# A change to a kernel

A Trainium2 kernel in raw Bass. Each change is traced through the code before it is run; then its result is given, and at the end why.

## The inputs

From the reference program:

~~~python
D_MODEL = 1024
BATCH = 1
SEQ = 512
DEPTH = 1
HEAD_DIM = 64
H_NSA = 4
H_DIL = 6
H_SB = 6
DIL_PAIRS = ((128, 1), (512, 4), (2048, 16))
N_DIL_GROUPS = len(DIL_PAIRS)
H_PER_DIL = H_DIL // N_DIL_GROUPS
CMP_LEN = 32
CMP_STRIDE = 16
CMP_HIDDEN = 128
SEL_BLOCK = 64
SEL_TOPK = 16
WIN_NSA = 512
Q_BLOCK = 128
D_FF = 4 * D_MODEL
N_SOFTMAX_HEADS = H_NSA + H_DIL
RMS_EPS = 1e-6
NEG_INF = -1e30
FORCE_BONUS = 1e4
NSA_Q_W = H_NSA * HEAD_DIM
NSA_KV_W = 6 * HEAD_DIM
NSA_GATE_W = 3 * H_NSA
DIL_W = 3 * H_DIL * HEAD_DIM
SB_W = 3 * H_SB * HEAD_DIM
D_PROJ = NSA_Q_W + NSA_KV_W + NSA_GATE_W + DIL_W + SB_W
PROJ_SPLITS = (NSA_Q_W, NSA_Q_W + NSA_KV_W, NSA_Q_W + NSA_KV_W + NSA_GATE_W,
               NSA_Q_W + NSA_KV_W + NSA_GATE_W + DIL_W)
D_CAT = (H_NSA + H_PER_DIL + H_SB) * HEAD_DIM
DEPTH_2 = 2
CHUNK = 64
N_MIXERS = 2
RWKV_HEAD = 64
RWKV_HEADS = D_MODEL // RWKV_HEAD
DECAY_LORA = 64
AAA_LORA = 64
MV_LORA = 32
GATE_LORA = 160
GN_EPS = 64e-5
CONV_WIDTH = 31
def setup_inputs(seed=0):
    out = dict(first_inputs(seed))
    for name, value in second_inputs(seed + 1).items():
        if name != "x":
            out[name + "_2"] = value
    return out
def setup_inputs(seed=0):
    import zlib
    import numpy as np
    out = dict(_drawn_inputs(seed))
    spreads = {}
    factors = {'norm_mix': 3.493,
     'qk_gain_nsa': 8.0,
     'qk_gain_dil': 8.0,
     'cmp_pe': 2.995,
     'mem_norm_g_2': 8.0,
     'norm_xattn_g_2': 8.0,
     'rwkv_w1_2': 3.434,
     'rwkv_w2_2': 3.43,
     'rwkv_ln_g_2': 3.316,
     'rwkv_ln_b_2': 8.0,
     'conv_b_in_2': 7.59,
     'conv_dw_b_2': 4.285,
     'conv_ln_g_2': 2.875,
     'conv_ln_b_2': 8.0,
     'conv_b_out_2': 5.16}
    for name, (base, spread) in spreads.items():
        noise = np.random.default_rng([zlib.crc32(name.encode()), seed]).standard_normal(out[name].shape)
        drawn = base * np.exp(spread * noise) if base else spread * noise
        out[name] = jnp.asarray(drawn.astype(out[name].dtype))
    for name, factor in factors.items():
        out[name] = (out[name] * factor).astype(out[name].dtype)
    return out
~~~

## The kernel

This version passes the check below. Parts that the changes do not touch are left out, as marked.

~~~python
from contextlib import ExitStack
import numpy as np
import concourse.bass as bass
from concourse import mybir
F32 = mybir.dt.float32
F32R = mybir.dt.float32r
ACT = mybir.ActivationFunctionType
ALU = mybir.AluOpType
AX = mybir.AxisListType
P = 128
T = 512
D = 1024
KD = D // P
HD = 64
NB = T // P
# ... lines 16 to 43 left out
WIDE = 66
# ... lines 45 to 68 left out
        self.k, self.at = k, start
# ... lines 70 to 81 left out
        self.chunk = 0
        self.first = self.limit = 0
# ... lines 84 to 122 left out
class Start:
# ... lines 124 to 139 left out
    def sync(self, sp):
        k = self.k
        for m in range(KD):
            sp.dma_start(k.x[:, m, :], self.a["x"][:, m, :]).then_inc(self.landed[m].sem, 16)
            if m % 2:
                n = m // 2
                sp.dma_start(k.raw[:, n, :], k.wall[k.first + n]).then_inc(self.slots[n].sem, 16)
    def tensor(self, pe):
        pe.wait_ge(self.made.sem, self.made(2 + len(self.EPS)))
    def scalar(self, act):
# ... lines 150 to 154 left out
        for m in range(KD):
            act.wait_ge(self.landed[m].sem, self.landed[m](16))
            act.activation(self.hs.hi[:, m, :], k.x[:, m, :], ACT.Copy, scale=k.vec("norm_mix", m)).then_inc(hi.sem, 1)
# ... lines 158 to 160 left out
            if m in (1, 3):
                n = m // 2
                act.wait_ge(self.slots[n].sem, self.slots[n](16))
                act.activation(k.w.hi[:, n, :], k.raw[:, n, :], ACT.Copy).then_inc(self.hi.sem, 1)
# ... lines 165 to 187 left out
    def gpsimd(self, g):
        k = self.k
        sq, ac, hi, lo = self.marks
        for m in range(KD):
# ... lines 192 to 194 left out
            else:
                g.wait_ge(ac.sem, ac(m))
                g.tensor_tensor(k.squares[:, :], k.squares[:, :], self.sq[:, m % 2, :], ALU.add).then_inc(ac.sem, 1)
# ... lines 198 to 203 left out
    k.first, k.limit = k.chunk, k.chunk + n_chunks
# ... lines 205 to 223 left out
class Linear:
# ... lines 225 to 239 left out
        self.chunk, self.c0 = k.chunk, k.chunk - k.first
# ... lines 241 to 274 left out
    def tensor(self, pe):
# ... lines 276 to 279 left out
        def sums(out, n, q, c, first, last):
# ... lines 281 to 336 left out
    def packed_tile(self, pe, m, out):
        kt, src, width = self.kt, self.src, self.width
        used, lo_r = self.marks[0], self.marks[3]
        for q in range(kt):
            n, place = divmod(m * kt + q, 8)
# ... lines 342 to 354 left out
    def split_hi(self, e, i, n):
# ... lines 356 to 360 left out
        e.activation(self.w.hi[:, s, :], self.raw[:, s, :], ACT.Copy).then_inc(hi_r.sem, 1)
# ... lines 362 to 367 left out
        used, through = self.marks[0], (m + 1) * self.kt
# ... lines 369 to 436 left out
def run(k, *stages):
    with k.nc.Block() as block:
        @block.sync
        def _(sp):
# ... lines 441 to 443 left out
        def _(pe):
# ... lines 445 to 447 left out
        def _(act):
# ... lines 449 to 451 left out
        def _(g):
# ... lines 453 to 455 left out
        def _(v):
# ... lines 457 to 464 left out
def copy_out(k, out, scale=1.0, width=T):
    used, free = k.marks("chunk_used", "bank_free")
    def act(e, i, j):
        e.wait_ge(used.sem, used(i * 4 + (j + 1)))
        e.activation(dyn(out, i * 4 + j)[:, 0:width], k.ps[:, j, 0:width], ACT.Copy, scale=scale).then_inc(free.sem, 1)
    return act
class ClosingTile:
# ... lines 472 to 474 left out
        self.k, self.last = k, last
# ... lines 476 to 479 left out
    def side(self, pe, h, after):
        k, last, m = self.k, self.last, KD - 1
# ... lines 482 to 484 left out
        for q in range(kt):
            n, place = divmod(m * kt + q, 8)
# ... lines 487 to 499 left out
    def sums(self, pe, h):
# ... lines 501 to 512 left out
    def tile(self, pe):
        k, last = self.k, self.last
        pe.wait_ge(last.evicted.sem, last.evicted(KD - 4 + RING))
        self.side(pe, 0, {})
        pe.wait_ge(last.added.sem, last.added(KD - 1))
        for b in range(4):
            pe.matmul(k.ps[:, 4 + b, 0:1], k.squares[:, b * P:(b + 1) * P], k.ones[:, 0:1], start=True, stop=False)
        pe.wait_ge(last.evicted.sem, last.evicted(KD - 1 + RING))
# ... lines 521 to 523 left out
    def squares(self, act):
        k, (product, added, squared, summed, root, inverse, spread) = self.k, self.closing
        act.wait_ge(self.last.added.sem, self.last.added(KD - 2))
        for h in range(2):
            act.wait_ge(added.sem, added(h + 1))
            act.activation(self.last.squared[:, 1, self.SIDES[h]], k.x[:, KD - 1, self.SIDES[h]], ACT.Square).then_inc(squared.sem, 1)
# ... lines 530 to 532 left out
    def evict(self, v, h):
# ... lines 534 to 536 left out
        else:
            used = self.last.marks[0]
            v.wait_ge(used.sem, used(KD * self.last.kt // 8))
        x = self.k.x[:, KD - 1, self.SIDES[h]]
        v.tensor_tensor(x, x, self.k.ps[:, 3 - h, self.SIDES[h]], ALU.add).then_inc(added.sem, 1)
# ... lines 542 to 554 left out
def residual(k, kt, src, tmp, per=1, bias=None, squares=True, gain=None, feed=None, early=None, bank=0, ready=None, prev=None,
# ... lines 556 to 582 left out
    def act(e, i, j):
# ... lines 584 to 594 left out
        e.activation(ahead.hi[:, m, :], k.x[:, m, :], ACT.Copy, scale=k.vec(gain, m)).then_inc(hi_r.sem, 1)
        e.activation(sqt[:, m % 2, :], k.x[:, m, :], ACT.Square).then_inc(sq.sem, 1)
    def pool(e, i, j):
# ... lines 598 to 603 left out
        else:
            e.wait_ge(ac.sem, ac(m))
            e.tensor_tensor(k.squares[:, :], k.squares[:, :], sqt[:, m % 2, :], ALU.add).then_inc(ac.sem, 1)
# ... lines 607 to 616 left out
class Projection:
# ... lines 618 to 625 left out
        self.sp, self.at, self.gw, self.valid = tile("sb_sp", 2, 1280), tile("sb_at", 2, 1280), tile("gates_w", KD, 12), \
# ... lines 627 to 633 left out
        for names, count in ((("gate_w_loaded",), 32), (("normed", "gate_sums"), KD), (("gates_made", "gates_masked"), 1),
                             (("transposed", "transposed_out"), 3),
                             (("z_ready", "softplus_log", "softplus_raw", "softplus_ready", "log_weights", "weights_raw",
                               "weights_ready"), n), (("softplus_steps",), 2 * n), (("sb_out", "sb_out_taken", "sb_out_hi"), self.H)):
            k.advance(count, *names)
    def linear(self, hs, ready):
        return Linear(self.k, N_PROJ, KD, hs, act=self.in_scalar, vector=self.in_vector, pool=self.in_pool,
                      fill=self.in_tensor, unroll=True, norm=True, ready=ready)
    def wait(self, e, name, n):
        e.wait_ge(self.s[name].sem, self.s[name](n))
    def done(self, ins, name, n=1):
        ins.then_inc(self.s[name].sem, n)
# ... lines 646 to 653 left out
        h, part = self.step(t)
# ... lines 655 to 673 left out
        h, part = self.step(t)
# ... lines 675 to 698 left out
        h, part = self.step(t)
# ... lines 700 to 704 left out
        h, part = self.step(4 * i + j)
# ... lines 706 to 746 left out
    def place(self, u):
        return 4 * (u // 4) + self.order(u // 4).index(u)
# ... lines 749 to 766 left out
    def accumulate(self, pe, u):
        k, (h, kb) = self.k, self.sticks[u]
        self.wait(pe, "softplus_ready", u + 1)
        mm = pe.matmul(k.ps[:, self.bank(u), 0:T - kb * P], k.negtri, self.cut(self.sp, u, T - kb * P), start=False,
                       stop=(kb == 3), skip_group_check=True)
        for later in range(kb + 1, 4):
            mm = pe.matmul(k.ps[:, self.bank(u), (later - kb) * P:T - kb * P], k.negones[:, :],
                           self.cut(self.sp, 4 * h + 3 - later, T - later * P), start=False, stop=(later == 3),
                           skip_group_check=True)
        self.done(mm, "log_weights")
    def values(self, pe, h):
        o = 64 * (h % 2)
        self.wait(pe, "weights_ready", 4 * h + 4)
        for kb in range(4):
            mm = pe.matmul(self.k.ps[o:o + 64, 4, kb * P:T], self.vt[:, kb, 4 + h // 2, o:o + 64],
                           self.cut(self.at, 4 * h + 3 - kb, T - kb * P), start=(kb == 0), stop=(kb == 3),
                           skip_group_check=True)
        self.done(mm, "sb_out")
    def absolutes(self, act, h):
        for u in self.order(h):
            w = T - self.sticks[u][1] * P
            self.wait(act, "z_ready", self.place(u) + 1)
# ... lines 789 to 792 left out
        for u in self.order(h):
            t = self.cut(self.sp, u, T - self.sticks[u][1] * P)
            self.wait(act, "softplus_steps", 4 * h + self.place(u) + 1)
# ... lines 796 to 833 left out
def prepare_mixers(k, a, pr, vt, far, kc, vc):
# ... lines 835 to 842 left out
    placed, w2_ld = k.sig("positions_loaded", "last_loaded")
    with k.tile("hn_sq", [P, 4, T], F32) as sq, k.tile("hn_rt", [P, 2, T], F32) as rt, \
# ... lines 845 to 849 left out
        def _(sp):
            c = CST["fan"]
            sp.dma_start(pos[:, :], a["cmp_pe"]).then_inc(placed.sem, 16)
# ... lines 853 to 857 left out
        def _(pe):
# ... lines 859 to 908 left out
        def _(act):
# ... lines 910 to 924 left out
            act.activation(hid_t[:, :, 0:N_CMP], k.ps[:, 3, 0:128].rearrange("p (c n) -> p c n", c=2)[:, :, 0:N_CMP],
                           ACT.Copy).then_inc(hc.sem, 1)
# ... lines 927 to 932 left out
        def _(v):
            v.wait_ge(placed.sem, placed(16))
            kv = pr[:, T_CMP, :].rearrange("p (n j) -> p j n", j=16)
            for half in range(2):
                v.tensor_tensor(raw[:, 16 * half:16 * half + 16, :], kv[:, :, half:half + N_CMP],
                                pos[:, 16 * half:16 * half + 16].unsqueeze(2).to_broadcast([P, 16, N_CMP]),
                                ALU.add).then_inc(raw_r.sem, 1)
# ... lines 940 to 959 left out
def softmax_mixers(k, pr, vt, gates, dist, dist_cmp, kc, vc, cat):
# ... lines 961 to 969 left out
    U = len(units)
# ... lines 971 to 973 left out
    part = Linear(k, KD, 3, Halves(cat.hi[:, 3:6, :], cat.lo[:, 3:6, :]), packed=True, unroll=True)
    added = part.marks[1]
    with k.tile("sm_p", [P, U - 4, T - P], F32) as p_even, k.tile("sm_pc", [P, 2, 4, 32], F32) as p_cmp, \
         k.tile("sm_st", [P, 2, 6, 32], F32) as st, nc.Block() as block:
        pt = vt[:, :, 4:7, :]
        NM, L, W, E, NMM, EL = range(6)
# ... lines 980 to 993 left out
        def _(sp):
            part.sync(sp)
        @block.tensor
        def _(pe):
# ... lines 998 to 1001 left out
            def scores(qb, u):
                g = qb * U + u
                qt, half, key = units[u][:3]
# ... lines 1005 to 1061 left out
        def _(v):
# ... lines 1063 to 1099 left out
            def taken(qb, n):
                m = 2 * qb + n
                part.wait_summed(v, m)
                v.tensor_tensor(k.x[:, m, :], k.x[:, m, :], k.ps[:, between(qb, n) % 4, :], ALU.add).then_inc(added.sem, 1)
            def sums(qb, i):
# ... lines 1105 to 1136 left out
        def _(act):
# ... lines 1138 to 1154 left out
            for qb in range(NB):
                for u in range(U):
# ... lines 1157 to 1162 left out
                    act.activation(pt[0:r, 0:nblk, g % 3, :], k.ps[0:r, 4 + g % 2, 0:nblk * P].rearrange(
                        "p (b t) -> p b t", b=nblk), ACT.Copy).then_inc(pt_r.sem, 1)
# ... lines 1165 to 1176 left out
        def _(gp):
# ... lines 1178 to 1195 left out
def first_block(k, a):
    nc = k.nc
    with ExitStack() as outer:
# ... lines 1199 to 1226 left out
        with nc.Block() as block:
            @block.vector
            def _(v):
# ... lines 1230 to 1238 left out
def mlp(k, room, hid, tmp, ready, early):
    half = F1 // P // 2
# ... lines 1241 to 1259 left out
        stages.append(Linear(k, half, KD, k.ahead, act=act, vector=vector, norm=(n == 0), bank=4, prev=KD,
                             ready=ready if n == 0 else None))
# ... lines 1262 to 1264 left out
        stages.append(residual(k, half, hid, tmp, per=2, squares=(n == 1), ready=made, prev=half, early=early if n else None))
    return stages
class Feed:
    def __init__(self, rec, i, whole, before=None):
        self.k, self.rec, self.i, self.whole, self.before = rec.k, rec, i, whole, before
# ... lines 1270 to 1273 left out
    def base(self, act, m):
# ... lines 1275 to 1279 left out
        act.activation(self.whole[:, m % self.n, :], rec.h[:, m, :], ACT.Copy, scale=rec.keep(self.i, m)).then_inc(based.sem, 1)
# ... lines 1281 to 1286 left out
    def rounded(self, act, m):
# ... lines 1288 to 1291 left out
        act.activation(self.rec.xs.hi[:, m, :], self.whole[:, m % self.n, :], ACT.Copy).then_inc(hi.sem, 1)
# ... lines 1293 to 1297 left out
class MixInputs:
# ... lines 1299 to 1345 left out
    def vector(self, v):
# ... lines 1347 to 1361 left out
        for m in range(KD):
# ... lines 1363 to 1365 left out
            for n, i in enumerate((1, 4, 5)):
# ... lines 1367 to 1369 left out
                rec.done(v.scalar_tensor_tensor(out, rec.h[:, m, 0:T - 1], k.vec("mu", 8 * i + m), out, ALU.mult, ALU.add),
# ... lines 1371 to 1375 left out
class Recurrence:
    C = 8
    L = 64
    ORDER = (0, 4, 1, 5, 2, 6, 3, 7)
    def __init__(self, k, a, low):
        self.k, self.a = k, a
        at = lambda kb: Arena(k, low + 1024 * kb)
        self.xs = at(32).split("xs", KD, T)
        self.h, self.vv = at(64).tile("h", KD, T), at(64).tile("vv", KD, T)
        self.RA, self.decay = at(80).tile("RA", 2, KD, T), at(80).tile("decay", KD, NB, P)
        self.K, self.first = at(112).tile("K", KD, T), at(112).tile("xm_first", KD, T)
# ... lines 1387 to 1397 left out
        self.E, self.Em, self.t0 = s.tile("E", 2, self.C, self.L + 1), s.tile("Em", 2, self.C, self.L + 1), at(172).tile("t0", T)
        s = at(151)
        self.outer, self.Ta = s.tile("outer", 2, 256), s.tile("Ta", 8, 32)
        self.bonus = s.tile("bonus_rows", T)
# ... lines 1402 to 1404 left out
        self.U, self.AX, self.PM = late.tile("U", 8, 64), late.tile("AX", 2, NB, P), late.tile("PM", 8, 320)
        self.KT, self.VT, self.GX = late.tile("KT", NB, P), late.tile("VT", NB, P), late.tile("GX", 2, NB, P)
        self.W, self.Q, self.S = late.tile("W", NB, 2, 64), late.tile("Q", NB, 2, 64), late.tile("S", self.C, 64)
        self.wide = late.tile("spread_late", D)
        self.turned = (self.q1, self.q2), (late.tile("blocks4", 32, 32), late.tile("blocks5", 32, 32))
        assert late.at <= low + 64 * 1024
        self.m = {n: k.marks(n) for n in (
            "lora_loaded", "lora_based", "lora_mixed", "mix_used", "lora_inner", "h_made", "constant_made",
            "heads_summed", "kk_root", "kk_inverse", "rate_sums", "rates", "rate_gains",
# ... lines 1414 to 1420 stand in the diff
        k.advance(3, "zeroed")
    def wait(self, e, name, n):
        e.wait_ge(self.m[name].sem, self.m[name](n))
    def done(self, ins, name, n=1):
        ins.then_inc(self.m[name].sem, n)
    def half(self, hh):
        return slice(64 * hh, 64 * hh + 64)
    def chunk(self, i):
        return slice(i * P, (i + 1) * P)
    def keep(self, i, m):
        return self.keeps[:, 8 * i + m:8 * i + m + 1]
    def load(self, e):
        for dst, src in ((self.lora_a[:, :, :], self.a["lora_a"]), (self.wb[:, :, :], self.a["lora_b"][:, 0:2, :]),
                         (self.spread[0:WIDE, :], self.a["consts"][0:WIDE, CST["spread"]:CST["spread"] + D])):
            self.done(e.dma_start(dst, src), "lora_loaded", 16)
    def build(self):
        k = self.k
        used, self.free = k.marks("chunk_used", "bank_free")
        self.feed_k = Feed(self, 2, self.first)
# ... lines 1440 to 1452 left out
    def sync(self, sp):
        sp.wait_ge(self.v_used.sem, self.v_used(KD))
        self.done(sp.dma_start(self.wide[0:WIDE, :], self.a["consts"][0:WIDE, CST["spread"]:CST["spread"] + D]),
# ... lines 1456 to 1474 left out
    def heads_sum(self, pe, m):
        pe.wait_ge(self.k_free.sem, self.k_free(m + 1 + RING))
        self.done(pe.matmul(self.k.ps[0:WIDE, 7, :], self.k.own(m), self.sq[:, m % 2, :], start=(m == 0),
                            stop=(m == KD - 1)), "heads_summed")
    def keys_tensor(self, pe, t):
        k, wait, done = self.k, self.wait, self.done
# ... lines 1481 to 1495 left out
        k, wait, done = self.k, self.wait, self.done
# ... lines 1497 to 1562 left out
        k, wait, done = self.k, self.wait, self.done
# ... lines 1564 to 1571 left out
        k, wait, done = self.k, self.wait, self.done
# ... lines 1573 to 1583 left out
        wait, done = self.wait, self.done
# ... lines 1585 to 1588 left out
        wait, done = self.wait, self.done
# ... lines 1590 to 1604 left out
        k, wait, done = self.k, self.wait, self.done
# ... lines 1606 to 1642 left out
        k, wait = self.k, self.wait
# ... lines 1644 to 1653 left out
    def gather(self, act, p):
        k = self.k
        blocks = self.q0 if p < 4 else self.q3
        at = slice(8 * (p % 4), 8 * (p % 4) + 8)
# ... lines 1658 to 1661 left out
        for g in range(4):
            s = slice(32 * g, 32 * g + 32)
            self.done(act.activation(blocks[s, :, at].rearrange("p t u -> p u t"),
                                     k.ps[s, 4:6, :].rearrange("p b (u t) -> p (b u) t", u=4)[:, :, s], ACT.Copy),
                      "gathered")
    def values_scalar(self, act, i, j):
        k, wait, done = self.k, self.wait, self.done
# ... lines 1669 to 1675 left out
        act.activation(self.vv[:, t, :], k.ps[:, j, :], ACT.Copy).then_inc(self.v_free.sem, 1)
        for p in ((1,), (3,), (4,), (6,), (), (), (), ())[t]:
            if p == 4:
                wait(act, "bonus_sums", KD)
                done(act.activation(self.bonus[0:WIDE, :], k.ps[0:WIDE, 7, :], ACT.Copy), "bonus_kept")
            self.gather(act, p)
    def solve_steps(self, v, batch):
        wait, done = self.wait, self.done
# ... lines 1684 to 1694 left out
        for s in range(31):
# ... lines 1696 to 1701 left out
            done(v.tensor_tensor(x[:, s + 1:32, 0:cols], x[:, s + 1:32, 0:cols], tmp, ALU.add), "solve")
# ... lines 1703 to 1707 left out
        turned, straight = self.turned[batch]
        done(v.transpose(turned[:, :, :], x[:, :, :]), "solve")
        done(v.transpose(straight[:, :, :], x[:, :, :].rearrange("p t s -> p s t")), "solve")
        yield
    def place(self, g, p):
        wait, done = self.wait, self.done
        wait(g, "solve", 67 * (p // 4) + 67)
        if p:
            wait(g, "solved", 2 * p)
        turned, straight = self.turned[p // 4]
        at = slice(8 * (p % 4), 8 * (p % 4) + 8)
        for b in range(4):
            s, o = slice(32 * b, 32 * b + 32), 32 * (b % 2)
            done(g.tensor_copy(self.Tt[s, :, o:o + 32], turned[s, :, at].rearrange("p t u -> p u t")), "placed")
        for b in (0, 2):
            s = slice(32 * b, 32 * b + 32)
            done(g.tensor_copy(self.Ta[s, :, :], straight[s, :, at].rearrange("p t u -> p u t")), "placed")
    def tokens_tensor(self, pe, p, first, last):
        k, wait, done = self.k, self.wait, self.done
        if first:
            pass
        elif p == 0:
            wait(pe, "gathered", 4 * KD)
            wait(pe, "bonus_kept", 1)
# ... lines 1732 to 1740 stand in the diff
            for i in range(NB):
                mm = pe.transpose(k.ps[:, 3 + n, self.chunk(i)], src[:, self.chunk(i)], k.ident)
            done(mm, "by_token")
    def tokens_scalar(self, act, p):
        k, wait, done = self.k, self.wait, self.done
        if p == 0:
# ... lines 1747 to 1749 left out
        for n in range(4):
            wait(act, "by_token", 4 * p + n + 1)
            sums = k.ps[:, 3 + n, :]
            if n == 0:
                out, sums = self.AX[:, :, :, 0:64], sums.rearrange("p (i h c) -> p h i c", i=NB, h=2)
            elif n == 1:
                out = self.PM[:, :, 0:64].rearrange("p (h i) c -> p h i c", h=2)
                sums = sums.rearrange("p (i h c) -> p h i c", i=NB, h=2)
            else:
                out, sums = (self.KT, self.VT)[n - 2][:, :, :], sums.rearrange("p (i t) -> p i t", i=NB)
            done(act.activation(out, sums, ACT.Copy), "by_token_taken")
    def product_bank(self, i, hh):
        return ((7, 0), (3, 4))[i // 2][hh]
    def products_tensor(self, pe, p, part):
        k, wait, done = self.k, self.wait, self.done
        if part == 0:
            if p:
                wait(pe, "solved_taken", 2 * p)
            wait(pe, "vec", 4 * p + 4)
        else:
            wait(pe, "by_token_taken", 4 * p + 2)
        for i in (2 * part, 2 * part + 1):
            for n, src in enumerate((self.rate, self.K)):
                for e, hh in ((0, 0), (1, 1), (1, 0), (0, 1)):
                    o, at = self.half(hh), slice(P * i + 64 * e, P * i + 64 * e + 64)
                    c = 256 * (i % 2) + 128 * n
                    mm = pe.matmul(k.ps[self.half(e), self.product_bank(i, hh), c:c + P], src[o, p, at],
                                   self.RA[o, :, p, at], start=True, stop=True)
        done(mm, "products")
    def masks_vector(self, v, p, part):
        k, wait, done = self.k, self.wait, self.done
        wait(v, "products", 2 * p + part + 1)
        for hh in range(2):
# ... lines 1783 to 1807 stand in the diff
        for q in range(8):
            for e in range(2):
                o = self.half(e)
                mm = pe.matmul(k.ps[o, 6, 256 + 32 * q:256 + 32 * q + 32], self.U[o, q, :], self.Tt[o, q, 32:64], start=True,
                               stop=True)
# ... lines 1813 to 1820 stand in the diff
                for e in range(2):
                    o = self.half(e)
                    mm = pe.matmul(k.ps[o, (7, 0)[part], c:c + P], self.Tt[o, NB * hh + i, :], self.AX[o, hh, i, :], start=True,
                                   stop=True)
        done(mm, "solved")
    def moves_tensor(self, pe, p, part):
        k, wait, done = self.k, self.wait, self.done
        wait(pe, "solved_taken", 2 * p + part + 1)
        for i in (2 * part, 2 * part + 1):
            for e, hh in ((0, 0), (1, 1), (1, 0), (0, 1)):
                o = self.half(e)
                mm = pe.matmul(k.ps[self.half(hh), 3 + e, self.chunk(i)], self.GX[o, hh, i, 0:64], self.PM[o, NB * hh + i, 0:P],
                               start=True, stop=True)
        if part:
            done(mm, "moves")
    def seeds_tensor(self, pe, p):
        k, wait = self.k, self.wait
        if p:
            wait(pe, "y_taken", p)
        for i in range(NB):
            for e, hh in ((0, 0), (1, 1), (1, 0), (0, 1)):
                if (i, e) != (NB - 1, 1):
                    o, h = self.half(e), self.half(hh)
                    pe.matmul(k.ps[h, 1 + e, 64 * i:64 * i + 64], self.KT[o, i, h], self.VT[o, i, h], start=(i == 0), stop=False,
                              skip_group_check=True)
        for i in range(NB):
            for e, hh in ((0, 0), (1, 1), (1, 0), (0, 1)):
                o, h = self.half(e), self.half(hh)
                pe.matmul(k.ps[h, 1 + e, 256 + 64 * i:256 + 64 * i + 64], self.VT[o, i, h], self.PM[o, NB * hh + i, 192:256],
                          start=False, stop=False, skip_group_check=True)
    def solved_seeds_tensor(self, pe, p):
        k, wait, done = self.k, self.wait, self.done
        for i in range(NB):
# ... lines 1854 to 1861 stand in the diff
                mm = pe.matmul(k.ps[h, 1 + e, 256 + 64 * i:256 + 64 * i + 64], self.GX[o, hh, i, 64:P],
                               self.PM[o, NB * hh + i, 64:P], start=False, stop=False, skip_group_check=True)
        done(mm, "state_seed")
# ... lines 1865 to 1871 stand in the diff
            mm = pe.matmul(k.ps[o, 1 + e, 64 * i:64 * i + 64], self.W[o, i, e, :], self.S[o, c, :], start=False, stop=True,
                           skip_group_check=True)
# ... lines 1874 to 1880 stand in the diff
                o = self.half(hh)
                mm = pe.matmul(k.ps[o, 1 + e, 256 + 64 * i:256 + 64 * i + 64], self.S[o, c, :], self.Q[o, i, e, :], start=False,
                               stop=True, skip_group_check=True)
        if last == self.C:
            done(mm, "y_sums")
    def state_vector(self, v, p, c):
        k, wait, done = self.k, self.wait, self.done
        i, e = c // 2, c % 2
        if c:
            wait(v, "state_sums", 6 * p + c)
        else:
            wait(v, "state_seed", p + 1)
        done(v.tensor_scalar(self.S[:, c + 1, :], k.ps[:, 1 + e, 64 * i:64 * i + 64], self.sm[:, p, c:c + 1], None, ALU.mult),
             "state_made")
    def moves_vector(self, v, p):
        k, wait, done = self.k, self.wait, self.done
        wait(v, "moves", p + 1)
# ... lines 1898 to 1906 stand in the diff
        wait(act, "zeroed", 3)
        sums = k.ps[:, 6, 0:256].rearrange("p (u t) -> p u t", u=8)
        for r in (32, 96):
            done(act.activation(self.U[r:r + 32, :, 0:32], sums[r:r + 32, :, :], ACT.Copy), "u32_taken")
    def ak_v_scalar(self, act, p):
        k, wait, done = self.k, self.wait, self.done
        wait(act, "ak_v", p + 1)
        done(act.activation(self.AX[:, :, :, 64:P], k.ps[:, 5, :].rearrange("p (h i t) -> p h i t", h=2, i=NB), ACT.Copy),
             "ak_v_taken")
    def t32_scalar(self, act, p):
        k, wait, done = self.k, self.wait, self.done
        wait(act, "t32", p + 1)
        sums = k.ps[:, 6, 256:512].rearrange("p (u t) -> p u t", u=8)
        for r in (0, 64):
            done(act.activation(self.Tt[r:r + 32, :, 32:64], sums[r:r + 32, :, :], ACT.Copy), "t32_taken")
    def solved_scalar(self, act, p):
        k, wait, done = self.k, self.wait, self.done
        for part in range(2):
            wait(act, "solved", 2 * p + part + 1)
            done(act.activation(self.GX[:, :, 2 * part:2 * part + 2, :],
                                k.ps[:, (7, 0)[part], :].rearrange("p (h i t) -> p h i t", h=2, i=2), ACT.Copy), "solved_taken")
    def y_scalar(self, act, p):
        k, wait, done = self.k, self.wait, self.done
        wait(act, "y_sums", p + 1)
        done(act.activation(self.RA[:, 0, p, :].rearrange("p (i e t) -> p e i t", i=NB, e=2),
# ... lines 1932 to 1972 stand in the diff
                    self.moves_tensor(pe, p, part)
                self.solved_seeds_tensor(pe, p)
    def scalar(self, act):
# ... lines 1976 to 1988 stand in the diff
        self.wait(g, "key_normed", KD)
        for t in (self.Tt, self.Ta):
            self.done(g.memset(t[:, :, :], 0.0), "zeroed")
        self.wait(g, "zeroed", 2)
        self.place(g, 0)
# ... lines 1994 to 2001 stand in the diff
        for _ in self.solve_steps(v, 0):
# ... lines 2003 to 2027 stand in the diff
        self.k, self.a, self.z, self.mem, self.sqm, self.ms = k, a, z, mem, sq, ms
        self.y, self.bonus, self.inner = recurrence.RA[:, 0], recurrence.vv, recurrence.inner_g
        self.wb, self.picks = room.tile("gwb", 2, D), room.tile("gpick", -(-(N_CONST - CST["pick"]) // 8) * 8)
        self.sqt, self.rtt = room.tile("gsq", 2, T), room.tile("grt", 2, T)
        self.marks = k.marks("gn_mean", "gn_centred", "gn_squared", "gn_summed", "gn_root", "gn_inverse", "gn_spread",
# ... lines 2033 to 2045 left out
    def sync(self, sp):
# ... lines 2047 to 2051 left out
        for n in range(2):
            sp.dma_start(k.raw[:, n, :], k.wall[k.first + n]).then_inc(self.slots[n].sem, 16)
        sp.dma_start(self.wb[:, :, :], a["lora_b"][:, 2:4, :]).then_inc(ld.sem, 16)
        for n in range(2, k.lead):
            if n >= RING:
                sp.wait_ge(lo_r.sem, lo_r(n - RING + 1))
            sp.dma_start(k.raw[:, n % RING, :], k.wall[k.first + n]).then_inc(self.slots[n % RING].sem, 16)
# ... lines 2059 to 2065 left out
    def tensor(self, pe):
        k, y, rows = self.k, self.y, WIDE
# ... lines 2068 to 2103 left out
    def scalar(self, act):
# ... lines 2105 to 2114 left out
        def split(n):
            act.wait_ge(self.slots[n].sem, self.slots[n].base + 16)
            act.activation(k.w.hi[:, n, :], k.raw[:, n, :], ACT.Copy).then_inc(hi_r.sem, 1)
# ... lines 2118 to 2132 left out
        for m in range(KD):
            act.wait_ge(normed.sem, normed(m + 1))
            act.activation(self.ms.hi[:, m, :], self.mem[:, m, :], ACT.Copy).then_inc(hi.sem, 1)
    def rounded(self, act, m):
        nd, zh = self.marks[10], self.marks[11]
        act.wait_ge(nd.sem, nd(m + 1))
        act.activation(self.z.hi[:, m, :], self.y[:, m, :], ACT.Copy).then_inc(zh.sem, 1)
    def gpsimd(self, g):
        k, squared = self.k, self.memory[0]
        hi_r, lo_r = self.splits
        for n in range(1, KD):
# ... lines 2144 to 2146 left out
            g.tensor_tensor(self.sqm[:, 0, :], self.sqm[:, 0, :], self.sqm[:, n, :], ALU.add).then_inc(self.added.sem, 1)
# ... lines 2148 to 2150 left out
    def vector(self, v):
# ... lines 2152 to 2154 left out
        for m in range(KD):
            v.wait_ge(me.sem, me(m + 1))
            v.scalar_tensor_tensor(y[:, m, :], k.ps[:, m % 2, :], -1.0 / 64, y[:, m, :], ALU.mult, ALU.add).then_inc(ce.sem, 1)
# ... lines 2158 to 2193 left out
class MemoryKeys:
# ... lines 2195 to 2198 left out
    def taken(self, act, bank, m):
        act.wait_ge(self.used.sem, self.used(m + 1))
        out = self.km[:, m, :] if m < KD else self.raw[:, m - KD, :]
        act.activation(out, self.k.ps[:, bank + m % 4, 0:MEM], ACT.Copy).then_inc(self.free.sem, 1)
    def turn(self, pe, t):
        k = self.k
        if t == 0:
            pe.wait_ge(self.free.sem, self.free(2 * KD + RING))
            for n in range(4):
                mb, half = n % 2, n // 2
# ... lines 2209 to 2218 left out
class Attention:
    U = 16
# ... lines 2221 to 2241 left out
        return Linear(k, KD, KD, k.ahead, vector=vector, act=act, fill=self.tensor_step, norm=True, bank=4, unroll=True,
                      ready=ready, prev=KD)
# ... lines 2244 to 2302 left out
    def scalar_step(self, act, t):
# ... lines 2304 to 2312 left out
        if n is not None:
# ... lines 2314 to 2317 left out
            act.activation(self.pt[:, h % 2, :, qb * P:(qb + 2) * P].rearrange("p m (u t) -> p u m t", u=2),
                           k.ps[:, 2, :].rearrange("p (u m t) -> p u m t", u=2, m=2), ACT.Copy).then_inc(te.sem, 1)
        n = self.result(t)
        if n is not None:
            act.wait_ge(po.sem, po(n + 1))
            act.activation(self.out.hi[:, n, :], k.ps[:, self.out_bank(n), :], ACT.Copy).then_inc(oh.sem, 1)
# ... lines 2324 to 2336 left out
class Conformer:
# ... lines 2338 to 2371 left out
    def inputs_vector(self, v, i, j):
# ... lines 2373 to 2380 left out
        v.scalar_tensor_tensor(u[:, f, TAPS - 1:], k.ps[:, 4 + j - 1, :], k.vec("cb_in", f), sg[:, f % 2, :],
                               ALU.add, ALU.mult).then_inc(self.free.sem, 2)
# ... lines 2383 to 2410 left out
    def inputs_scalar(self, act, i, j):
# ... lines 2412 to 2422 left out
        for t in range(PE_TAPS):
            act.activation(self.diag[:, f % 4, t, :], k.ident, ACT.Copy, scale=self.tap(f, t)).then_inc(self.dg.sem, 1)
# ... lines 2425 to 2433 left out
        mm = pe.matmul(self.k.ps[:, 0, :], self.k.ones[:, :], self.y[:, m, :], start=(m == 0), stop=(m == KD - 1))
# ... lines 2435 to 2439 left out
        mm = pe.matmul(self.k.ps[:, 1, :], self.k.ones[:, :], self.sq[:, m, :], start=(m == 0), stop=(m == KD - 1))
# ... lines 2441 to 2449 left out
    def memory_vector(self, v, i, j):
# ... lines 2451 to 2456 left out
        for m in range(KD):
            v.scalar_tensor_tensor(y[:, m, :], k.ps[:, 0, :], -1.0 / D, y[:, m, :], ALU.mult, ALU.add).then_inc(ce.sem, 1)
# ... lines 2459 to 2472 left out
    def memory_scalar(self, act, i, j):
# ... lines 2474 to 2485 left out
        if m == 15:
            for n in range(KD):
# ... lines 2488 to 2490 left out
                act.activation(self.out.hi[:, n, :], y[:, n, :], ACT.Copy).then_inc(hi.sem, 1)
def conv_ffn(k, layer, at, tmp, ready, gain=None, closing=False):
# ... lines 2493 to 2499 left out
    before = 0
    for part, FT in enumerate(FFN_PARTS):
        used, free, ub_r, cv, silu, hi, lo = k.marks("chunk_used", "bank_free", "ffn_copied", "ffn_conv", "ffn_silu",
                                                     "hidden_hi", "hidden_lo")
        def act(e, i, j, free=free, cv=cv, silu=silu, hi=hi):
            f = 2 * i + j // 2
            if j % 2:
# ... lines 2507 to 2509 left out
                e.activation(a_.hi[:, f, :], tm[:, f % 2, :], ACT.Copy).then_inc(hi.sem, 1)
# ... lines 2511 to 2592 left out
    at = lambda kb: Arena(k, low + 1024 * kb)
# ... lines 2594 to 2596 left out
    k.lead, k.first, k.limit = RING + AHEAD, k.chunk, k.n_chunks
# ... lines 2598 to 2644 left out
    k.ps = nc.alloc_psum_tensor("ps", [P, 8, 512], F32)
# ... lines 2646 to 2655 left out
def chunks(w):
    K, M = w.shape
# ... lines 2658 to 2661 left out
def stream(w):
    K, M = w.shape
    tiles = w.reshape(K // P, P, M // P, P).transpose(2, 0, 1, 3).reshape(-1, 8, P, P)
    return np.ascontiguousarray(tiles.transpose(0, 2, 1, 3)).reshape(-1, P, 1024)
def interleave(w, pairs):
    K = w.shape[0]
# ... lines 2668 to 2756 left out
~~~

## The check

Each version is built for the chip and then run in the instruction-level simulator with its race detector on. The run must end, and the outputs must be finite and agree with the reference within bounds. A version can fail by a data race, a semaphore race, a deadlock, NaN or inf, wrong values, a read of memory that it has not written, or a refusal by the build. The simulator fills memory that was never written with NaN and refuses most reads of bytes that still belong to an earlier tile. The race detector takes semaphore waits and drains, with what follows from them, as order. Queue order serves between TensorE's matmuls and transposes, except in the row-tile case below; on another engine it does not order a compute instruction's write after an earlier compute instruction's read, whatever the distance. It also counts as data races, when nothing orders them, two engines on one PSUM bank and 32-partition quadrant, reads included; two matmuls from different row tiles of one tiling mode into one bank and quadrant; and two Pool instructions in which different Q7 cores both read or both write the same 16 partitions, the cores being counted from each operand's start partition. A wait on an engine's compute instruction covers its earlier compute instructions. Most reads of SBUF or PSUM bytes last written under another tensor's name are refused, padding included.

## Change 1, to the kernel above

~~~diff
--- before.py
+++ after.py
@@ -1414,7 +1414,7 @@
             "decay_sums", "decays", "key_gained", "bonus_in", "bonus_sums", "bonus_kept", "spread_sums", "bonus_out",
             "cumulated", "grown", "spread", "key_normed", "vec", "small", "early_products", "gathered", "zeroed", "solve",
             "placed", "by_token", "by_token_taken", "products", "masked", "ak_v", "ak_v_taken", "u32", "u32_taken",
-            "t32", "t32_taken", "solved", "solved_taken", "moves", "moves_taken", "state_seed", "state_sums", "state_made",
+            "t32", "t32_taken", "solved", "solved_taken", "moves", "moves_taken", "reads_kept", "reads_made", "state_seed", "state_sums", "state_made",
             "y_sums", "y_taken", "spread_loaded")}
         k.advance(48, "lora_loaded")
         k.advance(KD, "spread")
@@ -1732,9 +1732,10 @@
             pe.wait_ge(self.v_free.sem, self.v_free(KD + RING))
             wait(pe, "vec", 4 * KD)
         else:
-            wait(pe, "moves_taken", 4 * p)
+            wait(pe, "moves_taken", 2 * p)
+            wait(pe, "reads_kept", p)
         if first == 2 and p:
-            wait(pe, "bonus_out", p)
+            wait(pe, "ak_v_taken", p)
             wait(pe, "t32_taken", 2 * p)
         for n in range(first, last):
             src = (self.RA[:, 1, p, :], self.rate[:, p, :], self.K[:, p, :], self.vv[:, p, :])[n]
@@ -1783,25 +1784,32 @@
             q = NB * hh + 2 * part
             done(v.tensor_tensor(self.PM[:, q:q + 2, 64:320], k.ps[:, self.product_bank(2 * part, hh), :].rearrange("p (u t) -> p u t", u=2),
                                  k.cst("m4", 512).rearrange("p (u t) -> p u t", u=2), ALU.mult), "masked")
-    def u32_tensor(self, pe, p):
+    def u32_tensor(self, pe, p, part):
         k, wait, done = self.k, self.wait, self.done
-        wait(pe, "placed", 6 * p + 6)
-        wait(pe, "zeroed", 3)
-        wait(pe, "masked", 4 * p + 4)
-        wait(pe, "by_token_taken", 4 * p + 4)
-        for q in range(8):
-            for e in range(2):
-                o = self.half(e)
-                mm = pe.matmul(k.ps[o, 6, 32 * q:32 * q + 32], self.PM[o, q, 128:192], self.Ta[o, q, :], start=True, stop=True)
-        done(mm, "u32")
-    def ak_v_tensor(self, pe, p):
+        if part == 0:
+            wait(pe, "placed", 6 * p + 6)
+            wait(pe, "zeroed", 3)
+            wait(pe, "by_token_taken", 4 * p + 4)
+        wait(pe, "masked", 4 * p + 2 * part + 2)
+        for hh in range(2):
+            for i in (2 * part, 2 * part + 1):
+                q = NB * hh + i
+                for e in range(2):
+                    o = self.half(e)
+                    mm = pe.matmul(k.ps[o, 6, 32 * q:32 * q + 32], self.PM[o, q, 128:192], self.Ta[o, q, :], start=True, stop=True)
+        if part:
+            done(mm, "u32")
+    def ak_v_tensor(self, pe, p, part):
         k, wait, done = self.k, self.wait, self.done
-        for q in range(8):
-            for e in range(2):
-                o = self.half(e)
-                mm = pe.matmul(k.ps[o, 5, 64 * q:64 * q + 64], self.PM[o, q, 256:320], self.VT[o, q % NB, self.half(q // NB)],
-                               start=True, stop=True)
-        done(mm, "ak_v")
+        for hh in range(2):
+            for i in (2 * part, 2 * part + 1):
+                q = NB * hh + i
+                for e in range(2):
+                    o = self.half(e)
+                    mm = pe.matmul(k.ps[o, 5, 64 * q:64 * q + 64], self.PM[o, q, 256:320], self.VT[o, i, self.half(hh)],
+                                   start=True, stop=True)
+        if part:
+            done(mm, "ak_v")
     def t32_tensor(self, pe, p):
         k, wait, done = self.k, self.wait, self.done
         wait(pe, "u32_taken", 2 * p + 2)
@@ -1813,8 +1821,11 @@
         done(mm, "t32")
     def solved_tensor(self, pe, p, part):
         k, wait, done = self.k, self.wait, self.done
-        wait(pe, "t32_taken", 2 * p + 2)
-        wait(pe, "ak_v_taken", p + 1)
+        if part == 0:
+            wait(pe, "t32_taken", 2 * p + 2)
+            wait(pe, "ak_v_taken", p + 1)
+        else:
+            wait(pe, "bonus_out", p + 1)
         for hh in range(2):
             for i in (2 * part, 2 * part + 1):
                 c = P * (2 * hh + i % 2)
@@ -1854,8 +1865,8 @@
             for e, hh in ((0, 0), (1, 1), (1, 0), (0, 1)):
                 if (i, e) != (NB - 1, 1):
                     o, h = self.half(e), self.half(hh)
-                    pe.matmul(k.ps[h, 1 + e, 64 * i:64 * i + 64], self.PM[o, NB * hh + i, 0:64], self.GX[o, hh, i, 64:P],
-                              start=False, stop=False, skip_group_check=True)
+                    mm = pe.matmul(k.ps[h, 1 + e, 64 * i:64 * i + 64], self.PM[o, NB * hh + i, 0:64], self.GX[o, hh, i, 64:P],
+                                   start=False, stop=False, skip_group_check=True)
         for i in range(NB):
             for e, hh in ((0, 0), (1, 1), (1, 0), (0, 1)):
                 o, h = self.half(e), self.half(hh)
@@ -1865,7 +1876,7 @@
     def state_tensor(self, pe, p, c):
         k, wait, done = self.k, self.wait, self.done
         i, e = c // 2, c % 2
-        wait(pe, "moves_taken", 4 * p + 4)
+        wait(pe, "moves_taken", 2 * p + 2)
         wait(pe, "state_made", 7 * p + c)
         for hh in range(2):
             o = self.half(hh)
@@ -1874,7 +1885,9 @@
         done(mm, "state_sums")
     def y_tensor(self, pe, p, first, last):
         k, wait, done = self.k, self.wait, self.done
-        wait(pe, "state_made", 7 * p + 7)
+        if first == 1:
+            wait(pe, "reads_made", p + 1)
+        wait(pe, "state_made", 7 * p + last - 1)
         for c in range(first, last):
             i, e = c // 2, c % 2
             for hh in range(2):
@@ -1898,9 +1911,17 @@
         eye = k.cst("eye", 64).unsqueeze(1).to_broadcast([P, NB, 64])
         for e in range(2):
             sums = k.ps[:, 3 + e, :].rearrange("p (i t) -> p i t", i=NB)
-            r = self.RA[:, 0, p, :].rearrange("p (i e t) -> p i e t", i=NB, e=2)[:, :, e, :]
             done(v.tensor_tensor(self.W[:, :, e, :], sums[:, :, 0:64], eye, ALU.add), "moves_taken")
-            done(v.tensor_tensor(self.Q[:, :, e, :], sums[:, :, 64:P], r, ALU.add), "moves_taken")
+    def reads_scalar(self, act, p):
+        k, wait, done = self.k, self.wait, self.done
+        wait(act, "moves_taken", 2 * p + 2)
+        done(act.activation(self.Q[:, :, :, :].rearrange("p i e t -> p e i t"),
+                            k.ps[:, 3:5, :].rearrange("p e (i t) -> p e i t", i=NB)[:, :, :, 64:P], ACT.Copy), "reads_kept")
+    def reads_pool(self, g, p):
+        wait, done = self.wait, self.done
+        wait(g, "reads_kept", p + 1)
+        q = self.Q[:, :, :, :].rearrange("p i e t -> p (i e t)")
+        done(g.tensor_tensor(q, q, self.RA[:, 0, p, :], ALU.add), "reads_made")
     def u32_scalar(self, act, p):
         k, wait, done = self.k, self.wait, self.done
         wait(act, "u32", p + 1)
@@ -1932,41 +1953,51 @@
                             k.ps[:, 1:3, 256:512].rearrange("p e (i t) -> p e i t", i=NB), ACT.Copy), "y_taken")
     def spread_late(self, pe, p):
         k, wait, done = self.k, self.wait, self.done
-        wait(pe, "ak_v_taken", p + 1)
+        wait(pe, "masked", 4 * p + 2)
         wait(pe, "bonus_kept", 1)
         wait(pe, "spread_loaded", 16)
-        done(pe.matmul(k.ps[:, 5, :], self.wide[0:WIDE, self.chunk(p)], self.bonus[0:WIDE, :], start=True, stop=True),
+        done(pe.matmul(k.ps[:, 0, :], self.wide[0:WIDE, self.chunk(p)], self.bonus[0:WIDE, :], start=True, stop=True),
              "spread_sums")
     def bonus_vector(self, v, p):
         self.wait(v, "spread_sums", p + 1)
-        self.done(v.tensor_tensor(self.vv[:, p, :], self.vv[:, p, :], self.k.ps[:, 5, :], ALU.mult), "bonus_out")
+        self.done(v.tensor_tensor(self.vv[:, p, :], self.vv[:, p, :], self.k.ps[:, 0, :], ALU.mult), "bonus_out")
     def tensor(self, pe):
-        self.tokens_tensor(pe, 0, 0, 2)
-        self.tokens_tensor(pe, 0, 2, 4)
-        for part in range(2):
-            self.products_tensor(pe, 0, part)
         for p in range(KD + 1):
+            more, old = p < KD, p - 1
+            if more:
+                self.tokens_tensor(pe, p, 0, 2)
             if p:
-                if p < KD:
-                    self.tokens_tensor(pe, p, 0, 2)
-                self.state_tensor(pe, p - 1, 1)
-                if p < KD:
-                    self.tokens_tensor(pe, p, 2, 4)
-                self.state_tensor(pe, p - 1, 2)
-                if p < KD:
-                    self.products_tensor(pe, p, 0)
-                self.state_tensor(pe, p - 1, 3)
-                if p < KD:
-                    self.products_tensor(pe, p, 1)
-                for c in range(4, 7):
-                    self.state_tensor(pe, p - 1, c)
-                self.y_tensor(pe, p - 1, 1, self.C)
-            if p < KD:
-                self.u32_tensor(pe, p)
-                self.ak_v_tensor(pe, p)
+                self.state_tensor(pe, old, 1)
+            if more:
+                self.tokens_tensor(pe, p, 2, 4)
+            if p:
+                self.state_tensor(pe, old, 2)
+            if more:
+                self.products_tensor(pe, p, 0)
+            if p:
+                self.state_tensor(pe, old, 3)
+            if more:
+                self.products_tensor(pe, p, 1)
+            if p:
+                self.state_tensor(pe, old, 4)
+            if more:
+                self.u32_tensor(pe, p, 0)
+            if p:
+                self.state_tensor(pe, old, 5)
+            if more:
+                self.ak_v_tensor(pe, p, 0)
+            if p:
+                self.state_tensor(pe, old, 6)
+                self.y_tensor(pe, old, 1, 7)
+            if more:
+                self.u32_tensor(pe, p, 1)
+                self.ak_v_tensor(pe, p, 1)
+            if p:
+                self.y_tensor(pe, old, 7, self.C)
+            if more:
+                self.spread_late(pe, p)
                 self.t32_tensor(pe, p)
                 self.seeds_tensor(pe, p)
-                self.spread_late(pe, p)
                 for part in range(2):
                     self.solved_tensor(pe, p, part)
                 for part in range(2):
@@ -1976,13 +2007,14 @@
         for p in range(KD + 1):
             if p < KD:
                 self.tokens_scalar(act, p)
+                self.u32_scalar(act, p)
+                self.ak_v_scalar(act, p)
             if p:
                 self.y_scalar(act, p - 1)
             if p < KD:
-                self.u32_scalar(act, p)
-                self.ak_v_scalar(act, p)
                 self.t32_scalar(act, p)
                 self.solved_scalar(act, p)
+                self.reads_scalar(act, p)
     def gpsimd(self, g):
         fed = self.feed_v.handed
         g.wait_ge(fed.sem, fed(KD))
@@ -1994,8 +2026,10 @@
         g.wait_ge(self.v_used.sem, self.v_used(KD))
         self.wait(g, "placed", 6)
         self.done(g.memset(self.U[:, :, :], 0.0), "zeroed")
-        for p in range(1, KD):
-            self.place(g, p)
+        for p in range(KD):
+            if p + 1 < KD:
+                self.place(g, p + 1)
+            self.reads_pool(g, p)
     def vector(self, v):
         self.wait(v, "small", KD)
         self.wait(v, "vec", 4 * KD)
@@ -2003,25 +2037,29 @@
             pass
         steps = self.solve_steps(v, 1)
         v.wait_ge(self.v_used.sem, self.v_used(KD))
-        def some(p, count):
-            for _ in range(count if p <= 3 else 0):
+        def some(p, first, later):
+            for _ in range((first, later, later, later, 0, 0, 0, 0)[p]):
                 next(steps, None)
-        for part in range(2):
-            self.masks_vector(v, 0, part)
         for p in range(KD + 1):
+            more, old = p < KD, p - 1
             if p:
-                for c in range(3):
-                    self.state_vector(v, p - 1, c)
-                if p < KD:
-                    self.masks_vector(v, p, 0)
-                self.state_vector(v, p - 1, 3)
-                if p < KD:
-                    self.masks_vector(v, p, 1)
-                for c in range(4, 7):
-                    self.state_vector(v, p - 1, c)
-            if p < KD:
-                some(p, 9)
+                self.state_vector(v, old, 0)
+                self.state_vector(v, old, 1)
+                self.state_vector(v, old, 2)
+                self.state_vector(v, old, 3)
+            if more:
+                self.masks_vector(v, p, 0)
+            if p:
+                self.state_vector(v, old, 4)
+            if more:
+                self.masks_vector(v, p, 1)
+            if p:
+                self.state_vector(v, old, 5)
+                self.state_vector(v, old, 6)
+            if more:
+                some(p, 9, 4)
                 self.bonus_vector(v, p)
+                some(p, 4, 4)
                 self.moves_vector(v, p)
 class GroupNorm:
     def __init__(self, k, a, recurrence, z, mem, sq, ms, room):
~~~

### Trace

1. Hunks in order.
- Marks: adds `reads_kept`, `reads_made`.
- `tokens_tensor` (banks 3 to 6): `moves_taken` 4p becomes 2p, plus `reads_kept` p; `bonus_out` p becomes `ak_v_taken` p.
- `u32_tensor` (bank 6), `ak_v_tensor` (bank 5): split in two parts; `masked` 4p+2·part+2.
- `solved_tensor` (banks 7, 0): part 1 waits `bonus_out` p+1.
- `solved_seeds_tensor`: an added `mm =` only.
- `state_tensor`: `moves_taken` 2p+2.
- `y_tensor` (banks 1, 2): `reads_made` p+1, `state_made` 7p+last-1.
- `Q` is now made by `reads_scalar` (banks 3, 4) and `reads_pool` (adds `RA[:, 0, p]`).
- `spread_late`, `bonus_vector`: bank 5 becomes bank 0; wait `masked` 4p+2.
- New orders in `tensor`, `scalar`, `gpsimd`, `vector`; `some` gets new counts.

2. Counts. `moves_vector` gives 2 `moves_taken` per p, so 2p and 2p+2 fit. `masks_vector` gives 2 per part, so 4p+2 and 4p+4 fit. `u32`, `ak_v`, `y_sums` each rise once per p. `some`: p=0 takes 9+4=13 steps, p=1..3 take 8 each, 37 in all against 36 before; `next(steps, None)` tolerates the excess. `place(4)` waits `solve` 134. Before its `bonus_vector`, p=3 has done 33 steps and the last 4 follow with no dependence on `place(4)`. The counts agree.

3. Cycles at p=1, old=0. PE order: tokens(1,0,2), state1, tokens(1,2,4), state2, products0, state3, products1, state4, u32(0), state5, ak_v(0), state6, y(1,7), u32(1), ak_v(1), y(7,8), spread, t32. DVE order: state0..3, masks0, state4, masks1, state5, state6, bonus, moves.
- `state_vector` c waits `state_sums` 6p+c, PE's state c; PE's state c waits `state_made` 7p+c, DVE's state c-1.
- products1 waits only ACT `by_token_taken`. u32(0) needs masks0, which follows DVE state3 (PE state3, issued) and products0. PE state5 needs DVE state4. PE state6 needs DVE state5, behind masks1 (products1, issued).
- y(1,7) needs `reads_made` 1. Pool order is place(1), reads_pool(0), place(2). place(1) waits `solved` 2, from p=0. reads_pool(0) waits `reads_kept` 1, which ACT gives before tokens_scalar(1). place(2) waits `solved` 4, behind reads_pool(0), so nothing is blocked.
- ACT: u32_scalar(1), ak_v_scalar(1), y_scalar(0), t32_scalar(1) match the PE order. At p=8 only states and y remain.
No cycle appears.

4. Banks 1 and 2, TensorE y writes against DVE reads. Is y(old,1,7) in flight with a `state_vector` read? `state_vector` reads `k.ps[:, 1 + e, 64 * i:64 * i + 64]` on all 128 partitions, with e = c % 2. `y_tensor` writes `k.ps[o, 1 + e, 256 + 64 * i:...]`.
- The old call (1, 8) waited `state_made` 7p+7, that is all seven DVE reads c=0..6.
- The new call (1, 7) waits 7p+7-1 = 7p+6, which covers c=0..5 only. For old=0 the value is 6.
- DVE state6 has i=3, e=0 and reads bank 1, columns 192:256. It waits `state_sums` 6, given by PE state6, the instruction group directly before y(1,7).
- y(1,7) runs c=1..6. c=2, 4, 6 have e=0 and write bank 1, columns 320:384, 384:448, 448:512, on partitions 0:64 and 64:128.
- The other wait is `reads_made` 1. Its chain is Pool reads_pool(0), ACT reads_scalar(0), DVE moves_vector(0), all earlier than DVE state6. Earlier PE waits reach `masked` 6 (masks0) and `state_made` 6, also earlier in the DVE queue. So PE does not wait for DVE state6.
- In the other direction DVE state6 waits only on PE state6, which precedes the y matmuls.
The Trainium skill, PSUM — Partial Sum Buffer, states that two engines on one bank and quadrant collide even at disjoint columns. The check counts that pairing as a data race. The write at c=2 and the read at c=6 share bank 1 on all four quadrants, and no semaphore orders them. This first arises at PE trip p=1 and repeats for every old up to 7.

5. Does the state chain itself show the same unordered pairing in the passing version? PE state c writes bank 1+c%2 after `state_made` 7p+c, which covers DVE reads up to c-1; DVE c waits for PE c. PE c+1 waits for DVE c. That chain is strictly alternating, so step 4 is new. The call (7, 8) waits 7p+7 and is ordered. `S` operands for c=1..6 are written by DVE states 0..5, covered by 7p+6.

6. Bank 0. products(p,0) writes banks 7 and 0 after `solved_taken` 2p. masks0 reads them. `spread_late` waits `masked` 4p+2, covering that read. `bonus_vector` waits `spread_sums`. solved part 1 writes bank 0 after `bonus_out` p+1. Row tiles: products part 0 writes bank 0 from hh=1 rows, and completion is known through `masked`. solved part 0 writes bank 7, read by masks0, already waited for by u32(0). Closed.

7. `vv[:, p]`. `bonus_vector` overwrites it; the PE transpose read it in tokens(p,2,4). `spread_sums` is a later PE instruction, and a wait covers earlier ones. Ordered.

8. Bank 5. ak_v(p,0) writes it after tokens_scalar read it: u32(p,0) waited `by_token_taken` 4p+4. tokens(p+1,2,4) writes bank 5 after `ak_v_taken` p+1 and bank 6 after `t32_taken`. ACT reads bank 5 after `ak_v`, given by the last matmul of part 1. Bank 6: `u32_scalar` reads after part 1, t32 waits `u32_taken`. ak_v(0) needs PM from masks0 and ak_v(1) from masks1, each waited by the u32 part before it. These hold.

9. Banks 3, 4 and `Q`. `reads_scalar` waits `moves_taken` 2p+2, so it follows the DVE reads of those banks; tokens(p+1,0,2) waits `reads_kept` p+1. The write of `Q` for p follows PE y(p-1) reads: `moves` p is a later PE instruction, carried through DVE to ACT, and y(p-1) waited `reads_made` p, so the earlier Pool access is covered too. Shapes: out (e, i, t) = 2·4·64 against source 2·4·64. Pool operands are SBUF only, 512 columns in (i e t) order, matching the old view of `RA`. `y_scalar(p)` overwrites `RA[:, 0, p]` after `y_sums`, behind `reads_made`. Pool neighbours: reads_pool(0) and place(1) touch different tensors but share partitions with shifted cores (place starts at 32·b); they are ordered through `placed`, u32, `moves` only from place(p), not place(p+1). place(1) and reads_pool(0) therefore have no wait between them. If the Q7 rule counts across tensors this is a further data race, and the four `Tt` copies of one `place` avoid it by disjoint partitions. It is of the same class.

10. PM and masks at p. masks write `PM[..., 64:320]` after `products`, a PE instruction later than the p-1 readers. p=0 masks still follow the `v_used` wait. Settled by `products`.

11. Weighing. No build refusal or deadlock shows in the printed lines. The bank 1 pairing of step 4 has no ordering on any schedule, so the detector should report it at trip p=1 at the latest. The Pool pairing of step 9 is possible and of the same kind. The forecast is a data race, a PSUM bank conflict between y(0,1,7) and `state_vector(0, 6)`.

Verdict before the run: it fails with a data race (chance of passing: 5 in 100).

### Result

The version failed with a data race.

~~~text
RaceCondition: Serialization hazard (Pool instruction with Q7 core 0 reading SBUF partitions 32-47 then Pool instruction with Q7 core 2 reading SBUF partitions 32-47): the earlier instruction is Pool instruction #260 and engine Pool is only synchronized with Pool instructions through #258 when the current instruction issues; two Q7 cores both reading, or both writing, the same 16 SBUF partitions at the same time can corrupt data and hang the Pool engine (seen on trn2 hardware). Make the Pool engine wait for the earlier instruction's completion before it issues the current one.
Earlier instruction:
I-9516 :  PL TensorCopy out=[dt.float32@Tt_71_3667_set+16416:[[512, 32], [64, 8], [1, 32]]] in=[dt.float32@blocks1_68_3664_set+32776:[[1024, 32], [1, 8], [32, 32]]]  update:S[x5_landed]++1
Current instruction:
I-9522 :  PL TensorTensor wait:S[reads_kept]>=1 out=[dt.float32@Q_79_3675_set:[[512, 128], [1, 512]]] in=[dt.float32@Q_79_3675_set:[[512, 128], [1, 512]], dt.float32@RA_42_3638_set:[[8192, 128], [1, 512]]] op=AluOpType.add  update:S[reads_made]++1
~~~

## Trying a fix

Step 9 found it: `Tt` copy #260, from `place(1)`, and `reads_pool(0)`'s `TensorTensor` both read partitions 32-47 on cores 0 and 2; `reads_kept` brings Pool only through #258. The repair is a `placed` wait. Step 4's bank 1 pairing also needs mending, with `state_made` 7p+7.

~~~diff
--- before.py
+++ after.py
@@ -1888,5 +1888,5 @@
         if first == 1:
             wait(pe, "reads_made", p + 1)
-        wait(pe, "state_made", 7 * p + last - 1)
+        wait(pe, "state_made", 7 * p + 7)
         for c in range(first, last):
             i, e = c // 2, c % 2
@@ -1920,4 +1920,5 @@
     def reads_pool(self, g, p):
         wait, done = self.wait, self.done
+        wait(g, "placed", 6 * min(p + 2, KD))
         wait(g, "reads_kept", p + 1)
         q = self.Q[:, :, :, :].rearrange("p i e t -> p (i e t)")
~~~

Each `place` raises `placed` by 6, so `reads_pool(p)` now follows all of `place(p + 1)`; the cap fits the last trip. `place(p + 2)` needs `solved` 2p+4, which TensorE gives after waiting for `reads_made` p+1, so the reverse order holds. DVE state 6 needs only PE state 6 and `masks_vector` part 1, both fed before the y call, so no cycle appears. The residual risk is another fault hidden behind the first one, in a left-out line. Chance of passing: 88 in 100.

The patched version passed the check.

The pass confirms that both waits together satisfy the check, and that the `placed` wait removes the reported pair; the patched version was not run on a chip. The patch cures the fault. No run tested the `state_made` line alone, so step 4 rests on its counts. Given up are overlap of the add with the end of `place(p + 1)`, and of `y_tensor(old, 1, 7)` with DVE state 6. The `placed` wait could also stand in `gpsimd`, between the two calls.

## Why change 1 failed

The rule comes from the message and the check: it goes by partitions and by each operand's start, so different tensors do not excuse the pair. Before the change, copies of one `place` read disjoint partitions or shared their start, and `solved` 2p covered the previous `place`.

A chip is at risk: the message reports corruption and hangs on trn2. The Trainium skill, GPSIMD Engine Reference, says consecutive Pool instructions are no barrier between cores.

The trace in hindsight. The outcome was reached mainly by another cause than the one ranked first. Steps 4 and 11 put the bank 1 conflict ahead; step 9 named the reported pair under an "if", and step 11 left it as "possible". The result settles that doubt: the Q7 rule counts across tensors. The pair arises in trip p=0, before y(0,1,7) can pass `reads_made` 1. The reverse pair, `reads_pool(0)` then `place(2)`, was already ordered in the failing version: `place(2)` waits `solved` 4, which PE gives after y(0,1,7) has waited `reads_made` 1. Step 4's counts recompute correctly, but the failing run stopped before that point, and the patched version mends both places at once, so no run shows the bank 1 fault by itself. Step 2's claim that the last 4 solve steps do not depend on `place(4)` rested on left-out lines.

To carry over. When a new Pool instruction over all 128 partitions is interleaved with Pool instructions whose operands start at partition 32, 64 or 96, check that a completion wait separates it from both its earlier and its later neighbour, even when the tensors differ.
